# A change to a kernel

A Trainium2 kernel in Tile. Each change is traced through the code before it is run; then its result is given, and at the end why.

## The inputs

From the reference program:

~~~python
D_MODEL = 1024
BATCH = 1
SEQ = 1024
DEPTH = 1
GRID_W = 64
NA_WIDTH = D_MODEL // 2
NA_HEADS = 8
NA_HEAD_DIM = NA_WIDTH // NA_HEADS
WIN_ROWS_MAX = 8
WIN_COLS = 16
POOL_WIDTH = D_MODEL - NA_WIDTH
POOL_WINDOWS = (2, 4, 8, 16)
POOL_GROUPS = len(POOL_WINDOWS)
POOL_GROUP_DIM = POOL_WIDTH // POOL_GROUPS
MIX_WIDTH = NA_WIDTH + POOL_WIDTH
IN_WIDTH = 3 * NA_WIDTH + POOL_WIDTH
D_FF = -(-8 * D_MODEL // (3 * 256)) * 256
EPS = 1e-6
kernel_name = "hybrid_neighbourhood_attn_multiscale_pool_block"
_drawn_inputs = setup_inputs
def setup_inputs(seed: int = 0) -> dict:
    key = jax.random.key(seed)
    ks = jax.random.split(key, 14)
    f32 = jnp.float32
    nrm = lambda k, shape, fan_in: jax.random.normal(k, shape, f32) * fan_in ** -0.5
    gain = lambda k, shape: 1.0 + 0.02 * jax.random.normal(k, shape, f32)
    return {
        "x": jax.random.normal(ks[0], (BATCH, SEQ, D_MODEL), f32),
        "norm1_g": gain(ks[1], (DEPTH, D_MODEL)),
        "w_in": nrm(ks[2], (DEPTH, D_MODEL, IN_WIDTH), D_MODEL),
        "q_norm_g": gain(ks[3], (DEPTH, NA_HEAD_DIM)),
        "k_norm_g": gain(ks[4], (DEPTH, NA_HEAD_DIM)),
        "rpb": 0.1 * jax.random.normal(ks[5], (DEPTH, NA_HEADS, 2 * WIN_ROWS_MAX - 1, 2 * WIN_COLS - 1), f32),
        "w_pool": nrm(ks[6], (DEPTH, POOL_GROUPS, POOL_GROUP_DIM, POOL_GROUP_DIM), POOL_GROUP_DIM),
        "pool_scale": gain(ks[7], (DEPTH, POOL_WIDTH)),
        "w_out": nrm(ks[8], (DEPTH, MIX_WIDTH, D_MODEL), MIX_WIDTH),
        "norm2_g": gain(ks[9], (DEPTH, D_MODEL)),
        "w_gate": nrm(ks[10], (DEPTH, D_MODEL, D_FF), D_MODEL),
        "w_up": nrm(ks[11], (DEPTH, D_MODEL, D_FF), D_MODEL),
        "w_down": nrm(ks[12], (DEPTH, D_FF, D_MODEL), D_FF),
    }
def setup_inputs(seed=0):
    import zlib
    import numpy as np
    out = dict(_drawn_inputs(seed))
    spreads = {}
    factors = {'norm1_g': 4.401,
     'q_norm_g': 8.0,
     'k_norm_g': 8.0,
     'rpb': 17.868,
     'pool_scale': 4.978,
     'norm2_g': 12.57}
    for name, (base, spread) in spreads.items():
        noise = np.random.default_rng([zlib.crc32(name.encode()), seed]).standard_normal(out[name].shape)
        drawn = base * np.exp(spread * noise) if base else spread * noise
        out[name] = __import__('jax').numpy.asarray(drawn.astype(out[name].dtype))
    for name, factor in factors.items():
        out[name] = (out[name] * factor).astype(out[name].dtype)
    return out
~~~

## The kernel

This version passes the check below. Parts that the changes do not touch are left out, as marked.

~~~python
from contextlib import ExitStack
import concourse.bass as bass
import concourse.tile as tile
from concourse import mybir
from concourse._compat import with_exitstack
from concourse.masks import make_identity
F32 = mybir.dt.float32
F32R = mybir.dt.float32r
AF = mybir.ActivationFunctionType
ALU = mybir.AluOpType
AX = mybir.AxisListType
PSUM = bass.MemoryType.PSUM
P = 128
DM = 1024
T = 1024
KC = DM // P
NT = T // P
NPAIR = 4
HD = 64
DFF = 2816
NFC = DFF // P
EPS = 1e-6
NEG = -1.0e30
BIG = 3.0e38
CG0 = [0, 1, 3, 4]
COLPAT = [0, 1, 1, 2]
QR = [[0, 1], [0, 1, 2], [1, 2, 3], [2, 3]]
# ... lines 28 to 37 stand in the diff
    cp = ctx.enter_context(tc.tile_pool(name="cp", bufs=1))
    sp = ctx.enter_context(tc.tile_pool(name="sp", bufs=SLOTS))
    tq = ctx.enter_context(tc.tile_pool(name="tq", bufs=3))
    mmp = ctx.enter_context(tc.tile_pool(name="mmp", bufs=3, space=PSUM))
    ssp = ctx.enter_context(tc.tile_pool(name="ssp", bufs=2, space=PSUM))
    ptp = ctx.enter_context(tc.tile_pool(name="ptp", bufs=2, space=PSUM))
    pop = ctx.enter_context(tc.tile_pool(name="pop", bufs=1, space=PSUM))
    def slot(dt, name, shape=None):
        return sp.tile(shape or [P, 1024], dt, tag="t4", name=name)
    def touch(a):
        nc.gpsimd.memset(a.bitcast(F32)[:, 0:1], 0.0)
    def bank(pool, name):
        return pool.tile([P, 512], F32, tag="b", name=name)
    sm_sb = cp.tile([P, 14], F32, name="sm_sb")
    nc.scalar.dma_start(out=sm_sb, in_=sm)
    g1_sb, psc_sb, gqk = sm_sb[:, 0:8], sm_sb[:, 8:12], sm_sb[:, 12:14]
# ... lines 54 to 70 stand in the diff
        nc.scalar.activation(y, a, AF.Exp, scale=-0.5)
        nc.vector.tensor_tensor(out=a, in0=y, in1=y, op=ALU.mult)
        nc.vector.scalar_tensor_tensor(out=a, in0=a, scalar=-0.5, in1=v, op0=ALU.mult, op1=ALU.mult)
        nc.vector.scalar_tensor_tensor(out=y, in0=a, scalar=1.5, in1=y, op0=ALU.add, op1=ALU.mult)
    def split(h, l, src):
        nc.scalar.copy(h, src)
        nc.vector.tensor_tensor(out=l, in0=src, in1=h.bitcast(F32), op=ALU.subtract)
    raws = {}
    def fetch(key, src, shape, mk=None):
        name = "raw_" + "_".join(str(i) for i in key)
        raws[key] = mk(name) if mk else slot(F32, name, shape)
        nc.sync.dma_start(out=raws[key], in_=src)
# ... lines 83 to 91 stand in the diff
        fetch(("w1", p, kk), w1[p, :, 2 * kk : 2 * kk + 2, :], [P, 2, 384])
    def cook_w1(p, kk):
        hs = slot(F32R, f"w1h_{p}_{kk}", [P, 2, 384])
        ls = slot(F32R, f"w1l_{p}_{kk}", [P, 2, 384])
        cook(("w1", p, kk), hs, ls)
        for i in range(2):
            wp_h[p, 2 * kk + i] = hs[:, i, :]
            wp_l[p, 2 * kk + i] = ls[:, i, :]
    acc = None
    def cook_x(k):
        nonlocal acc
        raw = raws.pop(("x", k))
        h = slot(F32R, f"xh_{k}")
        l = slot(F32R, f"xl_{k}")
        nc.scalar.activation(h, raw, AF.Copy, scale=g1_sb[:, k : k + 1])
        sq = slot(F32, f"xsq_{k}")
        nc.scalar.activation(sq, raw, AF.Square)
        nc.vector.scalar_tensor_tensor(
            out=l, in0=raw, scalar=g1_sb[:, k : k + 1], in1=h.bitcast(F32), op0=ALU.mult, op1=ALU.subtract
        )
        if k:
            nc.gpsimd.tensor_tensor(out=acc, in0=acc, in1=sq, op=ALU.add)
        else:
            acc = sq
# ... lines 116 to 142 stand in the diff
        (kh, kl), qf, (vnh, vnl) = kT[p], qT[p], vn[p]
        v8 = tq.tile([P, 8], F32, name=f"v8_{p}_{tt}", tag="v8")
        y8 = tq.tile([P, 8], F32, name=f"y8_{p}_{tt}", tag="y8")
        for i, ps in enumerate(pss):
            t = 2 * tt + i
            sq = tq.tile([P, 256], F32, name=f"sq_{p}_{t}", tag="sq", bufs=1)
            nc.scalar.activation(sq, ps[:, :256], AF.Square)
            s4 = tq.tile([P, 4], F32, name=f"s4_{p}_{t}", tag="s4")
            nc.vector.tensor_reduce(
                out=s4, in_=sq.rearrange("p (h d) -> p h d", d=HD), axis=AX.X, op=ALU.add
            )
            nc.vector.tensor_scalar(
                out=v8[:, 4 * i : 4 * i + 4],
                in0=s4,
                scalar1=1.0 / HD,
                scalar2=evx[:, t : t + 1],
                op0=ALU.mult,
                op1=ALU.add,
            )
        rsqrt(tq, y8, v8, 8, f"q{p}_{tt}")
        qk = []
        for i, ps in enumerate(pss):
            t = 2 * tt + i
            qn = tq.tile([P, 256], F32, name=f"qn_{p}_{t}", tag="qn", bufs=4)
            nc.vector.tensor_tensor(
                out=qn.rearrange("p (h d) -> p h d", d=HD),
                in0=ps[:, :256].rearrange("p (h d) -> p h d", d=HD),
                in1=y8[:, 4 * i : 4 * i + 4].unsqueeze(2).to_broadcast([P, 4, HD]),
                op=ALU.mult,
            )
            nc.scalar.activation(vnh[:, t, :], ps[:, 256:384], AF.Copy, scale=rstd[:, t : t + 1])
            nc.vector.scalar_tensor_tensor(
                out=vnl[:, t, :],
                in0=ps[:, 256:384],
                scalar=rstd[:, t : t + 1],
                in1=vnh[:, t, :].bitcast(F32),
                op0=ALU.mult,
                op1=ALU.subtract,
# ... lines 181 to 199 stand in the diff
            nc.sync.dma_start(out=s4[0:96, 0], in_=n4[32:128, :, 0, :])
            nc.sync.dma_start(out=s4[96:128, 0], in_=n4[0:32, :, 1, :])
            nc.sync.dma_start(out=s4[0:32, 1], in_=n4[96:128, :, 0, :])
            nc.sync.dma_start(out=s4[32:128, 1], in_=n4[0:96, :, 1, :])
    mixf = {}
    wps = []
    def u_pool(up):
        ones = up.tile([P, P], F32, name="ones", bufs=1)
        nc.gpsimd.memset(ones, 1.0)
        edge = up.tile([P, 4, 16], F32, name="edge", bufs=1)
        for g, w in enumerate(POOL_W):
            h = w // 2
            for t in range(h):
# ... lines 213 to 228 stand in the diff
            wh, wl = wus[g]
            u = up.tile([P, T + 32], F32, name=f"u_{g}", tag="u")
            us[g] = u
            nc.gpsimd.memset(u[:, 0:16], 0.0)
            nc.gpsimd.memset(u[:, T + 16 : T + 32], 0.0)
            uv = u[:, 16 : 16 + T].rearrange("p (r k c e) -> p r c k e", r=4, k=4, c=8)
            rv = rb.rearrange("p (r c k e) -> p r c k e", r=4, c=8, k=4)
            for half in range(2):
                ps = bank(mmp, f"pu_{g}_{half}")
                hs = slice(half * 512, half * 512 + 512)
                for k in range(KC):
                    mm3(ps, wh[:, k], wl[:, k], xh[k][:, hs], xl[k][:, hs], k == 0, k == KC - 1)
                pv = ps.rearrange("p (r c k e) -> p r c k e", r=2, c=8, k=4)
                for i in range(2):
                    R = 2 * half + i
                    nc.vector.tensor_tensor(out=uv[:, R], in0=pv[:, i], in1=rv[:, R], op=ALU.mult)
        def u_win(g):
            u = us[g]
            w = POOL_W[g]
            hw = w // 2
            cur = u
            step = 1
            while step < w:
                nx = up.tile([P, T + 32], F32, name=f"pw_{g}_{step}", tag="pw")
                m = step // 2
                lo, hi = (1, T + 32) if step == 1 else (step, T + 32 - step)
                if step == 1:
                    a, c = cur[:, 0 : T + 31], cur[:, 1 : T + 32]
                else:
                    a, c = cur[:, lo - m : hi - m], cur[:, lo + m : hi + m]
                nc.vector.tensor_tensor(out=nx[:, lo:hi], in0=a, in1=c, op=ALU.add)
                cur = nx
                step *= 2
            o = 16
            nc.vector.tensor_tensor(
                out=cur[:, o : o + hw], in0=cur[:, o : o + hw], in1=edge[:, g, 0:hw], op=ALU.mult
            )
            if hw > 1:
                e0 = o + T - hw + 1
                nc.vector.tensor_tensor(
# ... lines 269 to 271 left out
                    op=ALU.mult,
                )
            d = slot(F32, f"d_{g}")
            dh = slot(F32R, f"dh_{g}")
            dl = slot(F32R, f"dl_{g}")
            nc.vector.scalar_tensor_tensor(
                out=d, in0=cur[:, o : o + T], scalar=1.0 / w, in1=u[:, o : o + T], op0=ALU.mult, op1=ALU.subtract
            )
            split(dh, dl, d)
            y = slot(F32, f"y_{g}")
            yv = y.rearrange("p (r c k e) -> p r k c e", r=4, c=8, k=4)
            wph, wpl = wps[0][:, g], wps[1][:, g]
            for half in range(2):
                ps = bank((ssp, pop)[half], f"py_{g}_{half}")
                hs = slice(half * 512, half * 512 + 512)
                mm3(ps, wph, wpl, dh[:, hs], dl[:, hs], True, True)
                pv = ps.rearrange("p (r k c e) -> p r k c e", r=2, k=4, c=8)
                for i in range(2):
                    nc.scalar.activation(
                        yv[:, 2 * half + i], pv[:, i], AF.Copy, scale=psc_sb[:, g : g + 1]
                    )
            mixf[4 + g] = y
        for g in range(4):
            if g < 2:
                fetch_wu(g + 2)
            fetch_w1(1, g)
            if g < 3:
                cook_wu(g + 1)
            u_mm(g)
            if g:
# ... lines 302 to 314 stand in the diff
        fetch_w1(0, i)
# ... lines 316 to 329 stand in the diff
    proj_alloc(0)
    cook_wu(0)
# ... lines 332 to 498 stand in the diff
    def cook_wo(c2, nh):
        ts_ = [slot(F32R, f"wo_{c2}_{nh}_{nm}", [P, 2, 512]) for nm in range(2)]
        cook(("wo", c2, nh), *ts_)
# ... lines 502 to 539 stand in the diff
        ts_ = slice(t % 4 * P, t % 4 * P + P)
        hf = t // 4
        for i, c in enumerate(cs):
            mm3(
                ps,
                mix[c, hf, 0][:, ts_],
                mix[c, hf, 1][:, ts_],
                wo[c, nh, 0],
                wo[c, nh, 1],
# ... lines 549 to 564 stand in the diff
    nc.sync.dma_start(out=g2b, in_=g2.to_broadcast([P, DM]))
# ... lines 566 to 572 stand in the diff
        nonlocal nbk
        hf = tt // 2
        v = tq.tile([P, 2], F32, name=f"v2_{tt}", tag="v2")
        y = tq.tile([P, 2], F32, name=f"y2_{tt}", tag="y2")
        h2s = []
        for i in range(2):
            t = 2 * tt + i
            h2 = slot(F32, f"h2_{t}")
            ss = tq.tile([P, 1], F32, name=f"s2_{t}", tag="s2")
            nc.scalar.activation(h2, x2[t], AF.Square, accum_out=ss)
            nc.vector.tensor_scalar(
                out=v[:, i : i + 1], in0=ss, scalar1=1.0 / DM, scalar2=EPS, op0=ALU.mult, op1=ALU.add
            )
            h2s.append(h2)
        rsqrt(tq, y, v, 2, f"h{tt}")
        for i in range(2):
            nc.vector.scalar_tensor_tensor(
                out=h2s[i], in0=x2[2 * tt + i], scalar=y[:, i : i + 1], in1=g2b, op0=ALU.mult, op1=ALU.mult
            )
        ts_ = slice(tt % 2 * 256, tt % 2 * 256 + 256)
        for kk in range(4):
            pt = bank(banks2[nbk % 3], f"ht_{tt}_{kk}")
            nbk += 1
# ... lines 596 to 602 stand in the diff
                hT[hf, kk, 0][:, :, ts_], hT[hf, kk, 1][:, :, ts_], pt.rearrange("p (s n) -> p s n", s=2)
            )
    wgu = {}
    ffn_loads = []
    for fc in range(NFC + 2):
        if fc < NFC:
            ffn_loads += [("g", fc), ("u", fc)]
        if fc >= 2:
            ffn_loads.append(("d", fc - 2))
    nfetch = ncook = 0
    def cook_ffn(n):
        nonlocal nfetch, ncook
        for _ in range(n):
            while nfetch < min(ncook + 3, len(ffn_loads)):
                nm, fc = ffn_loads[nfetch]
                src = {"g": wg, "u": wup, "d": wd}[nm][fc]
                fetch((nm, fc), src, [P, DM] if nm == "d" else [P, KC, P])
                nfetch += 1
            nm, fc = ffn_loads[ncook]
            shape = [P, DM] if nm == "d" else [P, KC, P]
            wgu[fc, nm] = (slot(F32R, f"w{nm}h_{fc}", shape), slot(F32R, f"w{nm}l_{fc}", shape))
            cook((nm, fc), *wgu[fc, nm])
            ncook += 1
# ... lines 626 to 635 stand in the diff
    norm2(2)
    norm2(3)
    ring = (mmp, ssp, mmp, ssp, mmp)
    ring8 = (mmp, ssp, ptp, mmp, pop, ssp, mmp, ptp)
    nrk = 0
    def fbank(name):
        nonlocal nrk
        r = ring if nrk < 8 else ring8
        nrk += 1
        return bank(r[nrk % len(r)], name)
    gt = {}
    def gate_up(fc, half):
        hs = slice(half * 512, half * 512 + 512)
        pss = []
        for nm in "gu":
            ps = fbank(f"p{nm}_{fc}_{half}")
            h, l = wgu[fc, nm]
            for k in range(KC):
                mm3(
                    ps,
                    h[:, k],
                    l[:, k],
                    hT[half, k // 2, 0][:, k % 2],
                    hT[half, k // 2, 1][:, k % 2],
                    k == 0,
                    k == KC - 1,
                )
            pss.append(ps)
        sg = tp2.tile([P, 512], F32, name=f"sg_{fc}_{half}", tag="sg")
        nc.scalar.activation(sg, pss[0], AF.Silu)
        nc.vector.tensor_tensor(out=sg, in0=pss[1], in1=sg, op=ALU.mult)
        split(gt[fc][0][:, hs], gt[fc][1][:, hs], sg)
    fc0 = 0
    for gi, gn in enumerate(GROUPS):
        fcs = range(fc0, fc0 + gn)
        for fc in fcs:
            gt[fc] = (slot(F32R, f"gh_{fc}"), slot(F32R, f"gl_{fc}"))
        if gi == 0:
            todo = [(0, 0), (1, 0), (0, 1), (1, 1), (2, 0), (2, 1), (3, 0), (3, 1)]
        else:
            todo = [(fc, half) for fc in fcs for half in range(2)]
        for fc, half in todo:
            if half == 0:
                cook_ffn(3 if fc < NFC - 2 else 1)
            gate_up(fc, half)
        for t in range(NT):
            ts_ = slice(t * P, t * P + P)
            for nh in range(2):
                ns = slice(nh * 512, nh * 512 + 512)
                ps = fbank(f"pd_{gi}_{t}_{nh}")
                for i, fc in enumerate(fcs):
                    mm3(
                        ps,
# ... lines 689 to 695 left out
                nc.vector.tensor_tensor(out=x2[t][:, ns], in0=ps, in1=x2[t][:, ns], op=ALU.add)
                if gi == len(GROUPS) - 1:
                    nc.sync.dma_start(out=out[t][:, ns], in_=x2[t][:, ns])
        fc0 += gn
def _tau(a):
    return a.reshape(4, 4, 8, 8, -1).transpose(0, 2, 1, 3, 4).reshape(T, -1)
def _bias_layout(np, rpb):
# ... lines 703 to 706 left out
    out = np.empty((NPAIR, 3, P, BW), rpb.dtype)
    for b, pat in ((0, 0), (1, 1), (3, 2)):
        for Q in (0, 1, 3):
            rs = QR[Q]
            n = np.arange(len(rs) * P)
            key_row = (rs[0] + n // P) * 4 + n // 8 % 4
            key_col = (CG0[b] + n // 32 % 4) * 8 + n % 8
            row, col = 4 * Q + rq, 16 * b + 8 * cg + c8
            r0, c0 = np.clip(row - 4, 0, 8)[:, None], np.clip(col - 8, 0, 48)[:, None]
            ok = (key_row >= r0) & (key_row < r0 + 8) & (key_col >= c0) & (key_col < c0 + 16)
            ri = np.where(ok, key_row - row[:, None] + 7, 15)
            ci = np.where(ok, key_col - col[:, None] + 15, 31)
            for pr in range(NPAIR):
                out[pr, pat, :, BCOL[Q] : BCOL[Q] + n.size] = pad[(2 * pr + j)[:, None], ri, ci]
    return out
def kernel(
    x, norm1_g, w_in, q_norm_g, k_norm_g, rpb, w_pool, pool_scale, w_out, norm2_g, w_gate, w_up, w_down
):
    import numpy as np
    import concourse.bacc as bacc
    from concourse.bass_utils import run_bass_kernel_spmd
    c = np.ascontiguousarray
    xt = c(_tau(np.asarray(x)[0]))
    w = np.asarray(w_in)[0].reshape(KC, P, 4, 4, P)
    w1 = w[:, :, :3].transpose(3, 1, 0, 2, 4).reshape(NPAIR, P, KC, 384)
    wu = w[:, :, 3].transpose(2, 1, 0, 3)
    col = lambda a: np.asarray(a)[0].reshape(KC, P, NFC, P).transpose(2, 1, 0, 3)
    small = [np.asarray(norm1_g)[0].reshape(KC, P), np.asarray(pool_scale)[0].reshape(4, P)]
    small += [np.tile(np.asarray(g)[0], 2)[None] for g in (q_norm_g, k_norm_g)]
    arrays = {
        "xT": c(xt.T).reshape(KC, P, T),
        "xt": xt.reshape(NT, P, DM),
        "w1": c(w1),
        "wu": c(wu),
        "rpbx": _bias_layout(np, np.asarray(rpb)[0]),
        "wpool": c(np.asarray(w_pool)[0].transpose(1, 0, 2)),
        "wout": c(np.asarray(w_out)[0].reshape(4, 2, P, 2, 512).transpose(0, 3, 2, 1, 4)),
        "wg": c(col(w_gate)),
        "wup": c(col(w_up)),
        "wd": c(np.asarray(w_down)[0]).reshape(NFC, P, DM),
        "g2": c(np.asarray(norm2_g)),
        "sm": c(np.concatenate([g.T for g in small], axis=1)),
# ... lines 749 to 754 left out
    out = nc.dram_tensor("out_x", (NT, P, DM), F32, kind="ExternalOutput").ap()
# ... lines 756 to 763 left out
~~~

## The check

Each version is built for the chip and then run in the instruction-level simulator with its race detector on. The run must end, and the outputs must be finite and agree with the reference within bounds. A version can fail by a data race, a semaphore race, a deadlock, NaN or inf, wrong values, a read of memory that it has not written, or a refusal by the build. The simulator fills memory that was never written with NaN and refuses most reads of bytes that still belong to an earlier tile. Tile gives a tile its slot at its first write; tiles of one tag take their slots in the order in which the code first writes them, while other ready work may be reordered; a deadlock over slots is found when the kernel is built.

## Change 1, to the kernel above

~~~diff
--- before.py
+++ after.py
@@ -28,10 +28,10 @@
 RQ = [[0, 1], [0, 1, 2], [1, 2, 3], [2, 3]]
 BCOL = [0, 256, 256, 640]
 BW = 896
-PBASE = [0, 2, 4, 6]
+LAG = 2
 POOL_W = [2, 4, 8, 16]
 GROUPS = [4, 4, 4, 4, 3, 3]
-SLOTS = 43
+SLOTS = 45
 @with_exitstack
 def hybrid_block(ctx, tc, xT, xt, w1, wu, rpbx, wpool, wout, wg, wup, wd, g2, sm, out):
     nc = tc.nc
@@ -54,17 +54,18 @@
     qscale = cp.tile([P, 1], F32, name="qscale")
     ident = cp.tile([P, P], F32, name="ident")
     make_identity(nc, ident)
-    qbd = []
-    for i in range(2):
-        pair = []
-        for s in "hl":
-            q_ = cp.tile([P, 4, 2, 64], F32R, name=f"qbd{s}{i}")
-            nc.gpsimd.memset(q_.bitcast(F32), 0.0)
-            pair.append(q_)
-        qbd.append(pair)
     vx = cp.tile([P, NT], F32, name="vx")
     evx = cp.tile([P, NT], F32, name="evx")
     rstd = cp.tile([P, NT], F32, name="rstd")
+    pin = False
+    def mm(*a, **k):
+        i = nc.tensor.matmul(*a, **k)
+        if pin:
+            tc.keep_in_program_order(i)
+    def tr(*a):
+        i = nc.tensor.transpose(*a)
+        if pin:
+            tc.keep_in_program_order(i)
     def rsqrt(pool, y, v, n, nm):
         a = pool.tile([P, n], F32, name=f"rsq_{nm}", tag=f"rsq{n}")
         nc.scalar.activation(a, v, AF.Ln)
@@ -83,9 +84,9 @@
     def cook(key, h, l):
         split(h, l, raws.pop(key))
     def mm3(ps, lh, ll, rh, rl, start, stop):
-        nc.tensor.matmul(ps, lh, rh, start=start, stop=False)
-        nc.tensor.matmul(ps, lh, rl, start=False, stop=False)
-        nc.tensor.matmul(ps, ll, rh, start=False, stop=stop)
+        mm(ps, lh, rh, start=start, stop=False)
+        mm(ps, lh, rl, start=False, stop=False)
+        mm(ps, ll, rh, start=False, stop=stop)
     xh, xl = [], []
     wp_h, wp_l = {}, {}
     def fetch_w1(p, kk):
@@ -116,27 +117,24 @@
         xh.append(h)
         xl.append(l)
     kT, qT, vn, vs = {}, {}, {}, {}
-    def proj_mm(p, t, ps, ks):
-        for k in ks:
-            mm3(
-                ps[:, :384],
-                xh[k][:, t * P : t * P + P],
-                xl[k][:, t * P : t * P + P],
-                wp_h[p, k],
-                wp_l[p, k],
-                k == 0,
-                k == KC - 1,
-            )
+    def proj_mm(p, t, ps, k):
+        mm3(
+            ps[:, :384],
+            xh[k][:, t * P : t * P + P],
+            xl[k][:, t * P : t * P + P],
+            wp_h[p, k],
+            wp_l[p, k],
+            k == 0,
+            k == KC - 1,
+        )
     def proj_alloc(p):
         qf = slot(F32, f"qf_{p}")
         kh = slot(F32R, f"kh_{p}")
         kl = slot(F32R, f"kl_{p}")
         vnh = slot(F32R, f"vnh_{p}", [P, NT, P])
         vnl = slot(F32R, f"vnl_{p}", [P, NT, P])
-        vsh = slot(F32R, f"vsh_{p}", [P, 2, 4, P])
-        vsl = slot(F32R, f"vsl_{p}", [P, 2, 4, P])
-        kT[p], qT[p], vn[p], vs[p] = (kh, kl), qf, (vnh, vnl), (vsh, vsl)
-        for a in (qf, kh, kl, vnh[:, 0], vnl[:, 0], vsh[:, 0, 0], vsl[:, 0, 0]):
+        kT[p], qT[p], vn[p] = (kh, kl), qf, (vnh, vnl)
+        for a in (qf, kh, kl, vnh[:, 0], vnl[:, 0]):
             touch(a)
     qks = {}
     def proj_evac_a(p, tt, pss):
@@ -181,19 +179,20 @@
             )
             qk.append(qn)
         qks[p, tt] = qk
-    def proj_evac_b(p, tt):
+    def proj_evac_b(p, tt, pool=ptp):
         (kh, kl), qf = kT[p], qT[p]
         qk = qks.pop((p, tt))
-        pt = bank(ptp, f"qkt_{p}_{tt}")
+        pt = bank(pool, f"qkt_{p}_{tt}")
         for s in range(2):
             for i in range(2):
-                nc.tensor.transpose(
+                tr(
                     pt[:, s * 256 + i * P : s * 256 + i * P + P], qk[i][:, s * P : s * P + P], ident
                 )
         c = slice(tt * 256, tt * 256 + 256)
         nc.scalar.activation(qf[:, c], pt[:, 0:256], AF.Copy, scale=qscale)
         split(kh[:, c], kl[:, c], pt[:, 256:512])
     def proj_shift(p):
+        vs[p] = tuple(slot(F32R, f"vs{n}_{p}", [P, 2, 4, P]) for n in "hl")
         for nat, sh in zip(vn[p], vs[p]):
             n4 = nat.bitcast(F32).rearrange("p (r c) n -> p r c n", c=2)
             s4 = sh.bitcast(F32)
@@ -213,16 +212,16 @@
                 nc.gpsimd.memset(edge[:, g, t : t + 1], w / float(t + h))
             for t in range(1, h):
                 nc.gpsimd.memset(edge[:, g, 8 + t : 9 + t], w / float(w - t))
-        rb = up.tile([P, T], F32, name="rstd_bc", bufs=1)
+        rb = slot(F32, "rstd_bc")
         for half in range(2):
-            ps = bank(mmp, f"rb_{half}")
-            dg = up.tile([P, 4, P], F32, name=f"dg_{half}", tag="dg", bufs=2)
+            ps = bank(ssp, f"rb_{half}")
+            dg = up.tile([P, 4, P], F32, name=f"dg_{half}", tag="dg", bufs=1)
             for i in range(4):
                 t = 4 * half + i
                 nc.vector.tensor_scalar(
                     out=dg[:, i], in0=ident, scalar1=rstd[:, t : t + 1], scalar2=None, op0=ALU.mult
                 )
-            nc.tensor.matmul(ps, ones, dg.rearrange("p i n -> p (i n)"), start=True, stop=True)
+            mm(ps, ones, dg.rearrange("p i n -> p (i n)"), start=True, stop=True)
             nc.vector.tensor_copy(rb[:, half * 512 : half * 512 + 512], ps)
         us = {}
         def u_mm(g):
@@ -302,13 +301,23 @@
                 u_win(g - 1)
                 cook_w1(1, g - 1)
         cook_w1(1, 3)
-        u_win(3)
+        return u_win
     wus = {}
     def fetch_wu(g):
         fetch(("wu", g), wu[g], [P, KC, P])
     def cook_wu(g):
         wus[g] = (slot(F32R, f"wuh_{g}", [P, KC, P]), slot(F32R, f"wul_{g}", [P, KC, P]))
         cook(("wu", g), *wus[g])
+    sq_ = ExitStack()
+    qp = sq_.enter_context(tc.tile_pool(name="qp", bufs=1))
+    qbd = []
+    for i in range(2):
+        pair = []
+        for s in "hl":
+            q_ = qp.tile([P, 4, 2, 64], F32R, name=f"qbd{s}{i}")
+            nc.gpsimd.memset(q_.bitcast(F32), 0.0)
+            pair.append(q_)
+        qbd.append(pair)
     su = ExitStack()
     up = su.enter_context(tc.tile_pool(name="up", bufs=2))
     for i in range(4):
@@ -316,14 +325,12 @@
         fetch(("x", 2 * i), xT[2 * i], [P, T])
         fetch(("x", 2 * i + 1), xT[2 * i + 1], [P, T])
         if i == 3:
-            wpr = up.tile([P, 4, P], F32, name="wpr", bufs=1)
-            nc.sync.dma_start(out=wpr, in_=wpool)
+            fetch(("wp",), wpool, [P, 4, P])
     fetch_wu(0)
     for i in range(4):
         cook_w1(0, i)
         cook_x(2 * i)
         cook_x(2 * i + 1)
-    wps += [up.tile([P, 4, P], F32R, name=f"wp{i}", bufs=1) for i in range(2)]
     one1 = up.tile([P, 1], F32, name="one1", bufs=1)
     nc.gpsimd.memset(one1, 1.0)
     fetch_wu(1)
@@ -332,167 +339,213 @@
     NO = 6
     pj = [bank(pl, f"pj_0_{t}") for t, pl in enumerate((mmp, mmp, mmp, ssp, ssp, pop))]
     for k in range(KC):
+        if k == KC - 1:
+            ss_ps = pj[0][:, 384 : 384 + NT]
+            for t in range(NT):
+                mm(
+                    ss_ps[:, t : t + 1],
+                    acc[:, t * P : t * P + P],
+                    one1,
+                    start=False,
+                    stop=True,
+                    skip_group_check=True,
+                )
+            nc.vector.tensor_scalar(
+                out=vx, in0=ss_ps, scalar1=1.0 / DM, scalar2=EPS, op0=ALU.mult, op1=ALU.add
+            )
+            nc.vector.tensor_scalar(out=evx, in0=vx, scalar1=EPS, scalar2=None, op0=ALU.mult)
+            rsqrt(tq, rstd, vx, NT, "x")
+            nc.vector.scalar_tensor_tensor(
+                out=qscale, in0=gqk[:, 0:1], scalar=-(HD**-0.5), in1=gqk[:, 1:2], op0=ALU.mult, op1=ALU.mult
+            )
         for t in range(NO):
-            proj_mm(0, t, pj[t], (k,))
-    ss_ps = pj[0][:, 384 : 384 + NT]
-    for t in range(NT):
-        nc.tensor.matmul(
-            ss_ps[:, t : t + 1],
-            acc[:, t * P : t * P + P],
-            one1,
-            start=False,
-            stop=True,
-            skip_group_check=True,
-        )
-    nc.vector.tensor_scalar(out=vx, in0=ss_ps, scalar1=1.0 / DM, scalar2=EPS, op0=ALU.mult, op1=ALU.add)
-    nc.vector.tensor_scalar(out=evx, in0=vx, scalar1=EPS, scalar2=None, op0=ALU.mult)
-    rsqrt(tq, rstd, vx, NT, "x")
-    nc.vector.scalar_tensor_tensor(
-        out=qscale, in0=gqk[:, 0:1], scalar=-(HD**-0.5), in1=gqk[:, 1:2], op0=ALU.mult, op1=ALU.mult
-    )
-    for tt in range(3):
+            proj_mm(0, t, pj[t], k)
+    for t in (6, 7):
+        pj.append(bank(ptp, f"pj_0_{t}"))
+        for k in range(KC):
+            proj_mm(0, t, pj[t], k)
+    for tt in range(4):
         proj_evac_a(0, tt, pj[2 * tt : 2 * tt + 2])
-        if tt < 2:
-            pj.append(bank((ptp, mmp)[tt], f"pj_0_{NO + tt}"))
-            proj_mm(0, NO + tt, pj[-1], range(KC))
-        proj_evac_b(0, tt)
-    proj_evac_a(0, 3, pj[6:8])
-    proj_evac_b(0, 3)
-    proj_shift(0)
-    split(wps[0], wps[1], wpr)
-    u_pool(up)
-    su.close()
-    sa = ExitStack()
-    ap = sa.enter_context(tc.tile_pool(name="ap", bufs=1))
-    tp = sa.enter_context(tc.tile_pool(name="tp", bufs=3))
+        proj_evac_b(0, tt, (mmp, ssp, pop, ptp)[tt])
+    wp_hl = slot(F32R, "wp_hl", [P, 2, 4, P])
+    wps += [wp_hl[:, 0], wp_hl[:, 1]]
+    cook(("wp",), *wps)
+    u_win = u_pool(up)
     def attn_alloc(p):
         mf = slot(F32, f"mixf_{p}")
         mixf[p] = mf
         touch(mf)
+        proj_shift(p)
     nbs = {}
-    def attn_block(p, b):
-        mf = mixf[p]
+    def load_bias(p, b):
+        if b == 2:
+            nbs[p, 2] = nbs[p, 1]
+            return
+        nb = ap.tile([P, BW], F32, name=f"nb_{p}_{b}", tag="nb", bufs=2)
+        nc.sync.dma_start(out=nb, in_=rpbx[p, COLPAT[b]])
+        nc.gpsimd.tensor_scalar(out=nb, in0=nb, scalar1=-1.0, scalar2=1.0, op0=ALU.mult, op1=ALU.mult)
+        nbs[p, b] = nb
+    def spread_q(p, b):
+        qv = qT[p].rearrange("p (q b i) -> p q b i", q=4, b=4)
+        bh, bl = qbd[b % 2]
+        for qs in (slice(0, 2), slice(2, 4)):
+            for j in range(2):
+                pr = slice(64 * j, 64 * j + 64)
+                nc.scalar.copy(bh[pr, qs, j, :], qv[pr, qs, b, :])
+                nc.gpsimd.tensor_tensor(
+                    out=bl[pr, qs, j, :],
+                    in0=qv[pr, qs, b, :],
+                    in1=bh[pr, qs, j, :].bitcast(F32),
+                    op=ALU.subtract,
+                )
+    units = [(p, b, Q) for p in range(NPAIR) for b in range(4) for Q in range(4)]
+    es, pts, pos = {}, {}, {}
+    def scores(p, b, Q):
         kh, kl = (a.rearrange("p (r n) -> p r n", n=256) for a in kT[p])
-        qv = qT[p].rearrange("p (q b i) -> p q b i", q=4, b=4)
-        mv = mf.rearrange("p (q b i) -> p q b i", q=4, b=4)
-        if b != 2:
-            nb = ap.tile([P, BW], F32, name=f"nb_{p}_{b}", tag="nb", bufs=2)
-            nc.sync.dma_start(out=nb, in_=rpbx[p, COLPAT[b]])
-            nc.gpsimd.tensor_scalar(out=nb, in0=nb, scalar1=-1.0, scalar2=1.0, op0=ALU.mult, op1=ALU.mult)
-            nbs[p] = nb
-        nb = nbs[p]
         bh, bl = qbd[b % 2]
-        for j in range(2):
-            pr = slice(64 * j, 64 * j + 64)
-            nc.scalar.copy(bh[pr, :, j, :], qv[pr, :, b, :])
-            nc.gpsimd.tensor_tensor(
-                out=bl[pr, :, j, :], in0=qv[pr, :, b, :], in1=bh[pr, :, j, :].bitcast(F32), op=ALU.subtract
-            )
-        pth = tp.tile([P, 10, P], F32R, name=f"pth_{p}_{b}", tag="pth", bufs=2)
-        ptl = tp.tile([P, 10, P], F32R, name=f"ptl_{p}_{b}", tag="ptl", bufs=2)
+        nb = nbs[p, b]
         c0 = CG0[b] * 32
-        for Q in range(4):
-            rs = QR[Q]
-            n = len(rs) * P
-            ps = bank(ssp, f"s_{p}_{b}_{Q}")
-            rsl = slice(rs[0], rs[-1] + 1)
-            qh_ = bh[:, Q].rearrange("p j i -> p (j i)")
-            ql_ = bl[:, Q].rearrange("p j i -> p (j i)")
-            kh_, kl_ = kh[:, rsl, c0 : c0 + P], kl[:, rsl, c0 : c0 + P]
-            mm3(ps[:, :n], qh_, ql_, kh_, kl_, True, True)
-            e = tp.tile([P, 384], F32, name=f"e_{p}_{b}_{Q}", tag="e", bufs=4)
-            m = tp.tile([P, 1], F32, name=f"m_{p}_{b}_{Q}", tag="m")
-            nc.vector.tensor_tensor_reduce(
-                out=e[:, :n],
-                in0=ps[:, :n],
-                in1=nb[:, BCOL[Q] : BCOL[Q] + n],
-                scale=1.0,
-                scalar=BIG,
-                op0=ALU.add,
-                op1=ALU.min,
-                accum_out=m,
-            )
-            sm = tp.tile([P, 1], F32, name=f"sm_{p}_{b}_{Q}", tag="sm")
-            nc.scalar.activation(e[:, :n], e[:, :n], AF.Exp, bias=m, scale=-1.0, accum_out=sm)
-            r = tp.tile([P, 1], F32, name=f"r_{p}_{b}_{Q}", tag="r")
-            nc.vector.reciprocal(r, sm)
-            nc.vector.tensor_scalar(out=e[:, :n], in0=e[:, :n], scalar1=r, scalar2=None, op0=ALU.mult)
-            pt = bank(ptp, f"pt_{p}_{b}_{Q}")
-            for i in range(len(rs)):
-                nc.tensor.transpose(pt[:, i * P : i * P + P], e[:, i * P : i * P + P], ident)
-            at = [0, 1, 4, 7][Q]
-            sel = slice(at, at + 2 * len(rs) - 1, 2)
-            pv = pt[:, :n].rearrange("p (r i) -> p r i", i=P)
-            split(pth[:, sel, :], ptl[:, sel, :], pv)
-        po = bank(pop, f"po_{p}_{b}")
-        first = True
-        order = (1, 2, 0, 3)
-        for R in order:
-            q0 = RQ[R][0]
-            nq = len(RQ[R])
-            base = [0, 2, 5, 8][R]
-            if b == 0 or b == 3:
-                vh, vl = (a[:, 2 * R + (b == 3), :] for a in vn[p])
-            else:
-                vh, vl = (a[:, b - 1, R, :] for a in vs[p])
-            dst = po[:, q0 * P : (q0 + nq) * P]
-            ph = pth[:, base : base + nq, :].rearrange("p a i -> p (a i)")
-            pl = ptl[:, base : base + nq, :].rearrange("p a i -> p (a i)")
-            last = R == order[-1]
-            nc.tensor.matmul(dst, vh, ph, start=first, stop=False, skip_group_check=True)
-            nc.tensor.matmul(dst, vh, pl, start=False, stop=False, skip_group_check=True)
-            nc.tensor.matmul(dst, vl, ph, start=False, stop=last, skip_group_check=True)
-            first = False
-        pv = po.rearrange("p (q j i) -> p q j i", q=4, j=2)
-        for j in range(2):
-            pr = slice(64 * j, 64 * j + 64)
-            nc.scalar.copy(mv[pr, :, b, :], pv[pr, :, j, :])
-    def proj(p):
+        rs = QR[Q]
+        n = len(rs) * P
+        ps = bank(ssp, f"s_{p}_{b}_{Q}")
+        rsl = slice(rs[0], rs[-1] + 1)
+        mm3(
+            ps[:, :n],
+            bh[:, Q].rearrange("p j i -> p (j i)"),
+            bl[:, Q].rearrange("p j i -> p (j i)"),
+            kh[:, rsl, c0 : c0 + P],
+            kl[:, rsl, c0 : c0 + P],
+            True,
+            True,
+        )
+        e = tp.tile([P, 384], F32, name=f"e_{p}_{b}_{Q}", tag="e", bufs=4)
+        m = tp.tile([P, 1], F32, name=f"m_{p}_{b}_{Q}", tag="m")
+        nc.vector.tensor_tensor_reduce(
+            out=e[:, :n],
+            in0=ps[:, :n],
+            in1=nb[:, BCOL[Q] : BCOL[Q] + n],
+            scale=1.0,
+            scalar=BIG,
+            op0=ALU.add,
+            op1=ALU.min,
+            accum_out=m,
+        )
+        sm = tp.tile([P, 1], F32, name=f"sm_{p}_{b}_{Q}", tag="sm")
+        nc.scalar.activation(e[:, :n], e[:, :n], AF.Exp, bias=m, scale=-1.0, accum_out=sm)
+        r = tp.tile([P, 1], F32, name=f"r_{p}_{b}_{Q}", tag="r")
+        nc.vector.reciprocal(r, sm)
+        nc.vector.tensor_scalar(out=e[:, :n], in0=e[:, :n], scalar1=r, scalar2=None, op0=ALU.mult)
+        es[p, b, Q] = e
+    def transposes(p, b, Q):
+        e = es.pop((p, b, Q))
+        rs = QR[Q]
+        n = len(rs) * P
+        pt = bank(ptp, f"pt_{p}_{b}_{Q}")
+        for i in range(len(rs)):
+            tr(pt[:, i * P : i * P + P], e[:, i * P : i * P + P], ident)
+        for R in rs:
+            if (p, b, R) not in pts:
+                pts[p, b, R] = [
+                    tp.tile([P, len(RQ[R]), P], F32R, name=f"pt{h}_{p}_{b}_{R}", tag=f"pt{h}{R}", bufs=1)
+                    for h in "hl"
+                ]
+        for i, R in enumerate(rs):
+            h, l = (a[:, Q - RQ[R][0], :] for a in pts[p, b, R])
+            split(h, l, pt[:, i * P : i * P + P])
+    def values(p, b, R):
+        if R == 0:
+            pos[p, b] = bank(pop, f"po_{p}_{b}")
+        po = pos[p, b]
+        q0 = RQ[R][0]
+        nq = len(RQ[R])
+        if b == 0 or b == 3:
+            vh, vl = (a[:, 2 * R + (b == 3), :] for a in vn[p])
+        else:
+            vh, vl = (a[:, b - 1, R, :] for a in vs[p])
+        dst = po[:, q0 * P : (q0 + nq) * P]
+        ph, pl = (a.rearrange("p a i -> p (a i)") for a in pts.pop((p, b, R)))
+        mm(dst, vh, ph, start=R == 0, stop=False, skip_group_check=True)
+        mm(dst, vh, pl, start=False, stop=False, skip_group_check=True)
+        mm(dst, vl, ph, start=False, stop=R == 3, skip_group_check=True)
+        if R == 3:
+            mv = mixf[p].rearrange("p (q b i) -> p q b i", q=4, b=4)
+            pv = po.rearrange("p (q j i) -> p q j i", q=4, j=2)
+            for j in range(2):
+                pr = slice(64 * j, 64 * j + 64)
+                nc.scalar.copy(mv[pr, :, b, :], pv[pr, :, j, :])
+    def step(u):
+        if u < len(units):
+            p, b, Q = units[u]
+            if b == 0 and Q == 0:
+                attn_alloc(p)
+            nxt = units[u + 4 - Q] if u + 4 - Q < len(units) else None
+            if nxt and Q == 1:
+                load_bias(*nxt[:2])
+            if nxt and Q == 2:
+                spread_q(*nxt[:2])
+            scores(p, b, Q)
+        if 0 <= u - LAG < len(units):
+            transposes(*units[u - LAG])
+        if 0 <= u - LAG - 1 < len(units):
+            p, b, Q = units[u - LAG - 1]
+            for R in ((), (0,), (1,), (2, 3))[Q]:
+                values(p, b, R)
+    late = []
+    def flush():
+        while late:
+            proj_evac_b(late.pop(), 3)
+    def g_proj(p):
         proj_alloc(p)
-        pss = {}
-        for t in range(NT + 1):
-            if t < NT:
-                pss[t] = bank(mmp, f"pj_{p}_{t}")
-                proj_mm(p, t, pss[t], range(KC))
-                if t % 2:
-                    proj_evac_a(p, t // 2, (pss[t - 1], pss[t]))
-            if t and t % 2 == 0:
-                proj_evac_b(p, t // 2 - 1)
+        pss = [bank(mmp, f"pj_{p}_{t}") for t in range(3)]
+        n = 0
+        for kk in range(4):
+            for t in range(3):
+                for k in (2 * kk, 2 * kk + 1):
+                    proj_mm(p, t, pss[t], k)
+                    n += 1
+                    if n == 10:
+                        flush()
+                    yield
+        proj_evac_a(p, 0, pss[:2])
+        for t in range(3, NT):
+            pss.append(bank(mmp, f"pj_{p}_{t}"))
+            for k in range(KC):
+                proj_mm(p, t, pss[t], k)
+                yield
+            if t % 2:
+                proj_evac_a(p, t // 2, pss[t - 1 : t + 1])
+                if t < 7:
+                    proj_evac_b(p, t // 2 - 1)
             if p + 1 < NPAIR:
-                if t in (3, 5):
-                    fetch_w1(p + 1, (t - 3) // 2)
-                if t in (5, 7):
-                    cook_w1(p + 1, (t - 5) // 2)
-        proj_shift(p)
+                if t == 5:
+                    fetch_w1(p + 1, 0)
+                if t == 6:
+                    cook_w1(p + 1, 0)
+        proj_evac_b(p, 2)
+        late.append(p)
         if p + 1 < NPAIR:
-            fetch_w1(p + 1, 2)
-            fetch_w1(p + 1, 3)
-            cook_w1(p + 1, 2)
-            cook_w1(p + 1, 3)
-    for p in range(2):
-        attn_alloc(p)
-        for b in range(4):
-            attn_block(p, b)
-        proj(p + 1)
-    attn_alloc(2)
-    attn_block(2, 0)
-    attn_block(2, 1)
-    proj(3)
+            for i in range(1, 4):
+                fetch_w1(p + 1, i)
+                cook_w1(p + 1, i)
     mix = {}
-    def split_mix(cs):
-        for hf in range(2):
-            for nm in range(2):
-                s_ = slot(F32R, f"mx_{cs[0]}_{hf}_{nm}", [P, 2, 512]) if len(cs) == 2 else None
-                for i, c in enumerate(cs):
-                    mix[c, hf, nm] = s_[:, i] if s_ is not None else None
-        if len(cs) == 1:
+    def alloc_mix(cs):
+        if len(cs) == 2:
+            for hf in range(2):
+                for nm in range(2):
+                    s_ = slot(F32R, f"mx_{cs[0]}_{hf}_{nm}", [P, 2, 512])
+                    for i, c in enumerate(cs):
+                        mix[c, hf, nm] = s_[:, i]
+        else:
             for nm in range(2):
                 s_ = slot(F32R, f"mx_{cs[0]}_{nm}")
                 for hf in range(2):
                     mix[cs[0], hf, nm] = s_[:, 512 * hf : 512 * hf + 512]
-        for c in cs:
-            for hf in range(2):
-                split(mix[c, hf, 0], mix[c, hf, 1], mixf[c][:, 512 * hf : 512 * hf + 512])
+    def split_mix(c, hf):
+        src = mixf[c][:, 512 * hf : 512 * hf + 512]
+        nc.vector.tensor_copy(mix[c, hf, 0], src)
+        nc.gpsimd.tensor_tensor(
+            out=mix[c, hf, 1], in0=src, in1=mix[c, hf, 0].bitcast(F32), op=ALU.subtract
+        )
     wo = {}
     def fetch_wo(c2, nh):
         fetch(("wo", c2, nh), wout[c2, nh], [P, 2, 512])
@@ -502,38 +555,6 @@
         for i in range(2):
             for nm in range(2):
                 wo[2 * c2 + i, nh, nm] = ts_[nm][:, i]
-    attn_alloc(3)
-    for c2 in (2, 3):
-        fetch_wo(c2, 0)
-    attn_block(2, 2)
-    split_mix((4, 5))
-    cook_wo(2, 0)
-    fetch_wo(0, 0)
-    attn_block(2, 3)
-    split_mix((6, 7))
-    cook_wo(3, 0)
-    fetch_wo(1, 0)
-    split_mix((0, 1))
-    cook_wo(0, 0)
-    split_mix((2,))
-    cook_wo(1, 0)
-    x2 = [slot(F32, f"x2_{t}") for t in range(NT)]
-    for t in range(4):
-        nc.sync.dma_start(out=x2[t], in_=xt[t])
-    for c2 in (2, 3):
-        fetch_wo(c2, 1)
-    attn_block(3, 0)
-    cook_wo(2, 1)
-    fetch_wo(0, 1)
-    attn_block(3, 1)
-    cook_wo(3, 1)
-    fetch_wo(1, 1)
-    attn_block(3, 2)
-    cook_wo(0, 1)
-    cook_wo(1, 1)
-    attn_block(3, 3)
-    for t in range(4, 8):
-        nc.sync.dma_start(out=x2[t], in_=xt[t])
     def w_out(t, nh, cs, n):
         ps = bank(mmp, f"pw_{t}_{nh}_{n}")
         ns = slice(nh * 512, nh * 512 + 512)
@@ -549,16 +570,100 @@
                 i == 0,
                 i == len(cs) - 1,
             )
+            yield
         nc.vector.tensor_tensor(out=x2[t][:, ns], in0=ps, in1=x2[t][:, ns], op=ALU.add)
-    seven = (4, 5, 6, 7, 0, 1, 2)
-    for nh in range(2):
+    six = (4, 5, 6, 7, 0, 1)
+    eight = six + (2, 3)
+    x2 = []
+    def g_dense():
+        for p in range(1, 4):
+            yield from g_proj(p)
+        for c2 in (2, 3, 0):
+            fetch_wo(c2, 0)
+        for cs in ((4, 5), (6, 7), (0, 1)):
+            alloc_mix(cs)
+            cook_wo(cs[0] // 2, 0)
+            for c in cs:
+                split_mix(c, 0)
+        x2.extend(slot(F32, f"x2_{t}") for t in range(NT))
         for t in range(4):
-            w_out(t, nh, seven, 0)
+            nc.sync.dma_start(out=x2[t], in_=xt[t])
+        yield "wo"
+        gs = [w_out(t, 0, six, 0) for t in range(3)]
+        for i in range(len(six)):
+            for g in gs:
+                next(g)
+                yield
+        for g in gs:
+            next(g, None)
+        for c2 in (2, 3):
+            fetch_wo(c2, 1)
+        yield from w_out(3, 0, six, 0)
+        cook_wo(2, 1)
+        fetch_wo(0, 1)
+        cook_wo(3, 1)
+        cook_wo(0, 1)
+        for c2 in (1,):
+            fetch_wo(c2, 0)
+            fetch_wo(c2, 1)
+        for t in range(4):
+            yield from w_out(t, 1, six, 0)
+            for c in six[2 * t : 2 * t + 2]:
+                split_mix(c, 1)
+            nc.sync.dma_start(out=x2[4 + t], in_=xt[4 + t])
+            if t == 1:
+                cook_wo(1, 0)
+                alloc_mix((2,))
+                split_mix(2, 0)
+            if t == 2:
+                cook_wo(1, 1)
+                split_mix(2, 1)
+        for t in (4, 5):
+            gs[t - 4] = w_out(t, 0, eight, 2)
+            for _ in six:
+                next(gs[t - 4])
+                yield
+        tail.extend(gs[:2])
+    tail = []
+    def run(n):
+        for _ in range(n):
+            if next(dense, "end") in ("wo", "end"):
+                return True
+        return False
+    dense = g_dense()
+    pin = True
+    run(20)
+    u_win(3)
+    su.close()
+    sa = ExitStack()
+    ap = sa.enter_context(tc.tile_pool(name="ap", bufs=1))
+    tp = sa.enter_context(tc.tile_pool(name="tp", bufs=3))
+    load_bias(0, 0)
+    spread_q(0, 0)
+    for u in range(len(units) + LAG + 1):
+        if u % 16 == 14:
+            flush()
+        step(u)
+        if u < 43:
+            run(4)
+        elif u == 43:
+            run(1000)
+        elif u > 46:
+            run(3)
+    run(1000)
+    pin = False
     sa.close()
-    split_mix((3,))
+    sq_.close()
+    alloc_mix((3,))
+    for hf in range(2):
+        split_mix(3, hf)
     for t in range(4):
         for nh in range(2):
-            w_out(t, nh, (3,), 1)
+            for _ in w_out(t, nh, (2, 3), 1):
+                pass
+    for g in tail:
+        for _ in g:
+            pass
     sx = ctx.enter_context(tc.tile_pool(name="sx", bufs=1))
     tp2 = ctx.enter_context(tc.tile_pool(name="tp2", bufs=2))
     g2b = slot(F32, "g2b")
@@ -566,7 +671,9 @@
     hT = {}
     for nm in range(2):
         for kk in range(4):
-            hT[0, kk, nm] = sx.tile([P, 2, 512], F32R, name=f"hT_0_{kk}_{nm}")
+            nm_ = f"hT_0_{kk}_{nm}"
+            mk = slot(F32R, nm_, [P, 2, 512]) if nm and kk == 3 else sx.tile([P, 2, 512], F32R, name=nm_)
+            hT[0, kk, nm] = mk
     banks2 = (ptp, ptp, pop)
     nbk = 0
     def norm2(tt):
@@ -596,7 +703,7 @@
             for s in range(2):
                 for i in range(2):
                     k = 2 * kk + s
-                    nc.tensor.transpose(
+                    tr(
                         pt[:, s * 256 + i * P : s * 256 + i * P + P], h2s[i][:, k * P : k * P + P], ident
                     )
             split(
@@ -626,10 +733,10 @@
     norm2(0)
     norm2(1)
     cook_ffn(4)
-    eight = seven + (3,)
     for nh in range(2):
-        for t in range(4, 8):
-            w_out(t, nh, eight, 2)
+        for t in range(6 - 2 * nh, 8):
+            for _ in w_out(t, nh, eight, 2):
+                pass
     for nm in range(2):
         for kk in range(4):
             hT[1, kk, nm] = slot(F32R, f"hT_1_{kk}_{nm}", [P, 2, 512])
~~~

### Trace

1. Hunks in order.
- `LAG = 2`, `SLOTS` 43 to 45 (tag t4, 4096 B each).
- `qbd` moves from `cp` to a later pool `qp`. `mm`/`tr` wrap PE calls with an optional `keep_in_program_order`.
- `proj_mm` takes one `k`. `proj_alloc` loses the two vs slots, which `proj_shift` now allocates.
- `rb`, `wpr` and `wp0/1` move from `up` to t4; `dg` drops to one buffer; `rb` PSUM moves to ssp.
- The ss matmuls move before the k = 7 projections. pj 6 and 7 use ptp; the qkt banks use mmp, ssp, pop, ptp.
- Attention becomes `scores`/`transposes`/`values`, driven by `step(u)` over 64 units, with generator `g_dense` interleaved.
- The output projection is split into six, (2,3) and eight; `tail` keeps two groups open; `hT_0_3_1` becomes a slot.

2. Space. Per partition: slots +8192 B. `up` loses 4096 (`rb`), 2048 (`dg`), 2048 (`wpr`) and 4096 (`wp0/1`). In attention, the two pth/ptl pairs were 20480 B; the new `pt{h}{R}` tiles with 2+3+3+2 chunks of 512 B are 10240 B. `qbd`'s 8192 B merely changes pool. At FFN time `qp` is closed (−8192) and `sx` loses 4096. All three phases fall below the version that builds. Pools close in stack order: su, then sa, then `sq_`.

3. Does the moved ss group spoil pj_0_0? The k = 0, t = 0 matmul has start=True and clears the whole 2 KiB bank. The ss matmuls write columns 384..391 with start=False, so each overwrites, and `acc` is complete since `cook_x(7)` precedes. k = 7 then accumulates into columns 0..383, whose bits stay set. The Trainium skill says a synchronised read inside an open group is allowed, and Tile serializes the DVE read of `ss_ps` with PE on that bank. `skip_group_check=True` is on the ss calls; how the group check treats the resumed group is not shown. Numerically it is sound.

4. Initial banks. pj 0..5 fill mmp×3, ssp×2, pop; 6 and 7 fill ptp. `proj_evac_a(0,0)` reads pj 0 and 1, then the qkt bank takes mmp. tt=1 frees pj 3 for ssp, tt=2 frees pj 5 for pop, tt=3 frees ptp. Each request follows the last reader of a bank it can take. `rstd`, `evx` and `qscale` are written in the k = 7 branch, before those evacuations.

5. Are projections ready when attention needs them? `g_proj` yields 24 + 5·8 = 64 times. `run(20)` plus four per u gives 76 calls before u = 14, so `late` holds p=1 (or the n == 10 flush has emptied it) before `spread_q(1,0)`. Before u = 30 there are 140 calls, and p=2 needs 129. After u = 42 there are exactly 192, and u = 43 runs to "wo"; `flush()` at u = 46 precedes `spread_q(3,0)`. `attn_alloc(p)` at u = 16p therefore shifts a fully written vn.

6. Attention tiles. Unit u scores, u−2 transposes, u−3 values. `values` R=0 follows transposes of Q0 and Q1; R=1 follows Q2; R=2,3 follow Q3. The index `Q - RQ[R][0]` fills every chunk. With bufs=1, Q0 of the next block writes only R=0,1 tiles, whose values are already issued; R=2 is next written at Q1, after the step that issued R=2,3. `e` has four buffers for three live. nb: b=3 takes b=0's slot at (p,2,Q1), and the next p's b=0 takes b=1's slot after (p,2,Q3). `qbd` parity alternates, and the spread at Q2 overwrites the half last read one block earlier.

7. po: only R=0 has start=True, and it covers Q0,1. R=1 adds to Q0,1 and overwrites Q2, R=2 overwrites Q3, R=3 adds to Q2,3. Successive ranges overlap and PE order is pinned, so no later clear erases a partial sum. pop has one bank; the next R=0 follows both copies out.

8. Slots up to attention. After `u_pool`: x 16, kqv0 5, `wp_hl` 1, y 3, w1(1) 8 = 33. `proj_alloc(1)` gives 38 and `u_win(3)` peaks at 41, settling at 38 once `wp_hl` is freed. At u = 11, after w1(1) frees and w1(2) is cooked, there are 41, less qf_0 (last read by the u = 10 spread) = 40. `proj_alloc(2)` makes exactly 45.

9. At u = 25: 16+4+2+5+2+5+8 = 42 (two mixf, kqv1, vs1, kqv2, w1(2)), raw 43, and cook reaches 45. At u = 27 `proj_alloc(3)` meets x 16, y 4, mixf 2, kqv1 4, vs1 2, kqv2 5, w1(3) 8 = 41, so its fifth touch is number 46. Does it deadlock? It needs vs1's release, from `values` at u = 30. Those depend on p=1 tiles only. The pinned PE stream up to there has `g_proj(3)` matmuls into mmp, which need no vnl_3, and no other t4 tile is first written before u = 32. The first writer that needs vnl_3 is `proj_evac_a(3,0)` at call 153, u = 33. Other ready work may pass the waiting memset, so it is a delay and not a cycle. At u = 32 the count is 42 + 3 = 45.

10. Dense tail. At "wo" the first writes give about 34, since hf=1 mix tiles get slots only in `split_mix(c,1)`. At t = 2 (u = 61) there are 43 live; `split_mix(0,1)`/`(1,1)` peak at 45, x2[6] leaves 44, and `cook_wo(1,1)` asks for 45 and 46. The second gets mixf2's slot after `split_mix(2,1)`, which writes tiles that already have slots, or vs3's after u = 62. Neither depends on the waiting write. `cook_ffn(4)` peaks at 36 + 11 = 47, and the following `w_out` calls free wo without needing an FFN tile.

11. Coverage of x2. nh=0: t 0..3 six then (2,3); t 4,5 via `tail` with eight; t 6,7 in the last loop. nh=1: t 0..3 likewise; t 4..7 in the last loop (`6 - 2 * nh` = 4). After u = 46 the 20 trips make 60 calls, matching 18+6+24+12 yields, and the final `run(1000)` fills `tail`. The two open groups hold two mmp banks; the eight (2,3) calls use the third. mix[2], mix[3] and wo[2..3] are written before their reads.

12. Legality: `split_mix` uses DVE and GpSimd on SBUF only; spread and bias work on GpSimd is SBUF too. `pin` is read through the closure, so later assignments take effect. `hT_0_3_1` is one slot against two added.

13. Forecast. The riskiest places are the delayed touch of vnl_3 at u = 27, closed by vs1's last reads in `values` before `proj_evac_a(3,0)`, and the ss columns inside an open group, closed by start=True at k = 0 and the serialized read. No wrong value or unordered access was found; a pass is expected, with slot deadlock as the remaining risk.

Verdict before the run: it passes the check (chance of passing: 77 in 100).

### Result

The version passed the check.

## Why change 1 passed

A near version read memory that it had not written, or went out of bounds:

~~~text
RuntimeError: Attempt to read data for sbuf tensor qf_3_2538 (id: 448) accessed memory that's potentially conflicting with
  - dh_3_1047 (line 46, id: 166)
~~~

From that version to this one:

~~~diff
--- before.py
+++ after.py
@@ -642,5 +642,5 @@
     spread_q(0, 0)
     for u in range(len(units) + LAG + 1):
-        if u < len(units) and u % 16 == 0:
+        if u % 16 == 14:
             flush()
         step(u)
~~~

The easiest break is the last chunk of `qf_3`. `g_proj` leaves `proj_evac_b(p, 3)` in `late`, and only that call writes `qf[:, c]` for columns 768 to 1023; `touch` writes one column.

For p=1 and p=2 the next `g_proj` empties `late` at `if n == 10:`, in calls 74 and 138, before the 76 and 140 calls made ahead of u = 14 and 30. For p=3 no further `g_proj` exists. `spread_q(3, 0)` runs at u = 46 (block b = 3, Q = 2), and its second `qs` slice reads columns 768 to 831. `if u % 16 == 14:` calls `flush()` just before that step, so the write stands first in the code and Tile orders the read behind it.

The near version flushed at u = 0, 16, 32 and 48. At 48 the read of u = 46 has already been written into the program, so it found bytes of an earlier tile: the message names `qf_3` against `dh_3`, an older holder of those bytes. It does not name the reading instruction, but `qT` is read only in `spread_q`, and `spread_q(3, 0)` is the only such read of `qf_3` that stands before the flush at 48. The deciding rule, refusal of bytes still belonging to an earlier tile, comes from the stated check and the message.

The trace in hindsight. The forecast was right. Step 5 decided it: it counted 192 calls after u = 42, ran u = 43 to "wo", and placed `flush()` at u = 46 ahead of `spread_q(3,0)`, which is the line the near version lacks. Step 13 nevertheless ranked the touch of `vnl_3` and the ss columns as riskier.



Step 3 left the group check on the resumed `pj_0_0` group open, and steps 9 and 10 rested on other ready work passing a write that waits for a slot. The pass settles these for the build and the simulator only; a run on a chip is not run.

To carry over. When a change defers a tile's last write into a list emptied at fixed trips, check for the final producer, which has no successor to empty the list, that the flush stands before the first read of those columns in program order.
